# A change to a kernel

A Trainium2 kernel in Tile. Each change is traced through the code before it is run; then its result is given, and at the end why.

## The inputs

From the reference program:

~~~python
D_MODEL = 2048
BATCH = 1
SEQ = 256
DEPTH = 1
PLE_DIM = 256
D_FF = 5632
RET_HEADS = 8
RET_DK = 128
RET_DV = 256
RET_CHUNK = 128
RET_THETA = 10000.0
ATT_HEADS = 16
ATT_KV_HEADS = 4
ATT_DH = 64
WINDOW = 128
ATT_BLOCK = 128
ROPE_THETA = 500000.0
ROPE_DIMS = ATT_DH // 4
LN_EPS = 1e-5
GN_EPS = 1e-5
RET_QK = RET_HEADS * RET_DK
RET_V = RET_HEADS * RET_DV
ATT_Q = ATT_HEADS * ATT_DH
ATT_KV = ATT_KV_HEADS * ATT_DH
IN_SIZES = (RET_QK, RET_QK, RET_V, RET_V, ATT_Q, ATT_KV, ATT_KV, D_MODEL, D_MODEL)
D_IN = sum(IN_SIZES)
SPLIT_POINTS = tuple(int(v) for v in np.cumsum(IN_SIZES)[:-1])
kernel_name = "hybrid_retention_swa_sink_macaron_deepnorm"
_drawn_inputs = setup_inputs
def setup_inputs(seed: int = 0) -> dict:
    key = jax.random.key(seed)
    ks = jax.random.split(key, 20)
    f32 = jnp.float32
    beta = (8.0 * DEPTH) ** -0.25
    def nrm(k, shape, scale):
        return jax.random.normal(k, shape, f32) * scale
    x = jax.random.normal(ks[0], (BATCH, SEQ, D_MODEL), f32)
    p = jax.random.normal(ks[1], (DEPTH, BATCH, SEQ, PLE_DIM), f32)
    offset = jax.random.randint(ks[2], (BATCH, 1), 0, 4096, dtype=jnp.int32)
    positions = offset + jnp.arange(SEQ, dtype=jnp.int32)[None, :]
    ln_g = 1.0 + nrm(ks[3], (DEPTH, 4, D_MODEL), 0.02)
    ln_b = nrm(ks[4], (DEPTH, 4, D_MODEL), 0.02)
    w_ffn1_gu = nrm(ks[5], (DEPTH, D_MODEL, 2 * D_FF), D_MODEL ** -0.5)
    w_ffn1_down = nrm(ks[6], (DEPTH, D_FF, D_MODEL), beta * D_FF ** -0.5)
    w_in = nrm(ks[7], (DEPTH, D_MODEL, D_IN), D_MODEL ** -0.5)
    ret_gn_g = 1.0 + nrm(ks[8], (DEPTH, RET_V), 0.02)
    att_sinks = nrm(ks[9], (DEPTH, ATT_HEADS), 1.0)
    w_ret_out = nrm(ks[10], (DEPTH, RET_V, D_MODEL), RET_V ** -0.5)
    w_att_out = nrm(ks[11], (DEPTH, ATT_Q, D_MODEL), ATT_Q ** -0.5)
    w_mix_out = nrm(ks[12], (DEPTH, D_MODEL, D_MODEL), beta * D_MODEL ** -0.5)
    w_ffn2_gu = nrm(ks[13], (DEPTH, D_MODEL, 2 * D_FF), D_MODEL ** -0.5)
    w_ffn2_down = nrm(ks[14], (DEPTH, D_FF, D_MODEL), beta * D_FF ** -0.5)
    w_ple_gate = nrm(ks[15], (DEPTH, D_MODEL, D_MODEL), D_MODEL ** -0.5)
    w_ple_proj = nrm(ks[16], (DEPTH, PLE_DIM, D_MODEL), beta * PLE_DIM ** -0.5)
    return {"x": x, "p": p, "positions": positions, "ln_g": ln_g, "ln_b": ln_b,
            "w_ffn1_gu": w_ffn1_gu, "w_ffn1_down": w_ffn1_down, "w_in": w_in,
            "ret_gn_g": ret_gn_g, "att_sinks": att_sinks, "w_ret_out": w_ret_out,
            "w_att_out": w_att_out, "w_mix_out": w_mix_out, "w_ffn2_gu": w_ffn2_gu,
            "w_ffn2_down": w_ffn2_down, "w_ple_gate": w_ple_gate, "w_ple_proj": w_ple_proj}
def setup_inputs(seed=0):
    import zlib
    import numpy as np
    out = dict(_drawn_inputs(seed))
    spreads = {}
    factors = {}
    for name, (base, spread) in spreads.items():
        noise = np.random.default_rng([zlib.crc32(name.encode()), seed]).standard_normal(out[name].shape)
        drawn = base * np.exp(spread * noise) if base else spread * noise
        out[name] = __import__('jax').numpy.asarray(drawn.astype(out[name].dtype))
    for name, factor in factors.items():
        out[name] = (out[name] * factor).astype(out[name].dtype)
    return out
~~~

## The kernel

This version passes the check below. Parts that the changes do not touch are left out, as marked.

~~~python
from contextlib import ExitStack
import concourse.bass as bass
import concourse.tile as tile
from concourse import mybir
from concourse._compat import with_exitstack
from concourse.masks import make_identity
F32 = mybir.dt.float32
F32R = mybir.dt.float32r
I32 = mybir.dt.int32
U16 = mybir.dt.uint16
AF = mybir.ActivationFunctionType
ALU = mybir.AluOpType
PSUM = bass.MemoryType.PSUM
P = 128
S = 256
# ... lines 16 to 21 left out
LN_EPS = 1e-5
GN_EPS = 1e-5
KD = D // P
# ... lines 25 to 29 left out
FRONT_PAIRS = 3
# ... lines 31 to 35 left out
LATE = {"f1": 9, "f2": 6}
SEVEN_DOWN = (6, 7, 8, 9)
DOWN = {
    "f1": ("TTPTTPPSTSTSPSTSPSPSPP", "PTSTSTSPSPSPSPSPSPPPPP"),
    "f2": ("TTPTTPSTSTSPSTSPSPSPSP", "PTSTSTSPSPSPSPSPSPPPPP"),
# ... lines 41 to 48 left out
def layer(ctx: ExitStack, tc: tile.TileContext, io):
# ... lines 50 to 52 left out
    big = ctx.enter_context(tc.tile_pool(name="big", bufs=1))
    slots = ctx.enter_context(tc.tile_pool(name="slots", bufs=SLOTS))
    small = ctx.enter_context(tc.tile_pool(name="small", bufs=3))
    dram = ctx.enter_context(tc.tile_pool(name="dram", bufs=1, space=bass.MemoryType.DRAM))
# ... lines 57 to 59 left out
    def banks(name):
        return [bank(name + str(j)) for j in range(2)]
    def slot(shape, dt, name):
        return slots.tile(shape, dt, tag="slot", name=name)
    def half(name):
        return slot([P, 2, 256], F32, name)
    plan = []
    def chunk_of(key):
        name, at = key[0], key[1:]
# ... lines 69 to 80 left out
    class Chunk:
        def __init__(self, key, pieces=1, queue=None):
            src = chunk_of(key)
            self.key, self.paired = key, key[0].endswith("_gu") or key[0][-1] == "2"
            self.name = "_".join(map(str, key))
# ... lines 86 to 90 left out
        def make_hi(self):
            self.hi, self.lo = (slot(list(self.raw.shape), F32R, w + self.name) for w in "hl")
        def make_part(self, at):
            split(self.hi[:, :, at], self.lo[:, :, at], self.raw[:, :, at])
        def begin(self):
            self.hi = slot(list(self.raw.shape), F32R, "h" + self.name)
            act.copy(self.hi, self.raw)
        def end(self):
            self.lo = slot(list(self.raw.shape), F32R, "l" + self.name)
            dve.tensor_tensor(self.lo, self.raw, self.hi, ALU.subtract)
        def transfer(self):
            self.lo = slot(list(self.raw.shape), F32R, "l" + self.name)
            act.mul(self.lo, self.raw, -1.0)
            pool.dma_start(self.lo, self.raw.bitcast(F32R), accum_op=ALU.add)
# ... lines 105 to 110 left out
        def columns(self, kk):
            return self.of(self.hi, kk), self.of(self.lo, kk)
    class Unit:
        begun, begins, lead = False, 1, 1
    class Single(Unit):
# ... lines 116 to 118 left out
        def load(self, **how):
            self.chunk = Chunk(self.key, **how)
        def begin(self):
            self.chunk.begin()
        def make(self):
            self.chunk.end()
    class Transferred(Single):
        lead = 3
        def begin(self):
            self.chunk.transfer()
        def make(self):
            self.chunk.begin()
# ... lines 131 to 166 left out
    class Prepared(Seven):
        loads, makes, keeps, time = 6, 3, 7, 21
        def load(self):
# ... lines 170 to 173 left out
            for w, v in zip(("hu", "lu", "hv", "lv"), put_by_sums.pop(self.key)):
# ... lines 175 to 187 left out
    def sums_ahead(items, wait, every):
# ... lines 189 to 194 left out
        for j, (key, _) in enumerate(items):
            a, b = pairs.pop()
# ... lines 197 to 223 left out
    def fill(must=False):
        while True:
# ... lines 226 to 231 left out
            first = loaded[0] if loaded else plan[0] if plan else None
            queued += sum(u.time for u in loaded)
            if plan and queued < room["far"] and plan[0].loads + first.makes <= left:
                u = plan.pop(0)
# ... lines 236 to 245 left out
    def make_next():
        u = loaded.pop(0)
# ... lines 248 to 251 left out
        for j, v in enumerate(loaded[:3]):
# ... lines 253 to 256 left out
    def take(key):
        if not ready:
            fill(True)
        u = ready.pop(0)
        assert u.key == key, (u.key, key)
        return u
    def done(u):
        room["used"] -= u.keeps
        fill()
    def slots_for_weights(n, ahead=45, far=90):
        room.update(slots=n, ahead=ahead, far=far)
# ... lines 268 to 272 left out
    def run_side(n=1):
        for _ in range(n):
            if side:
                side.pop(0)()
        if lazy and next(lazy[0], "end") == "end":
            lazy.pop(0)
    def features_chunk(key, n_k, rhs, ps):
        c, chunks = key[-1], n_k // 4
        u = take(key)
        hi, lo = u.chunk.hi, u.chunk.lo
        def high(kk):
            k = 4 * c + kk
            for f in range(2):
                pe.matmul(
                    ps[f], hi[:, kk, f * P : (f + 1) * P], rhs(k),
                    start=k == 0, stop=k == n_k - 1,
                )
        def low(kk):
            k = 4 * c + kk
            for f in range(2):
                pe.matmul(
                    ps[f][:, :S], lo[:, kk, f * P : (f + 1) * P], rhs(k)[:, :S],
# ... lines 295 to 306 left out
        done(u)
        run_side()
    def features_out(groups, n_k, rhs, before=None):
        for c in range(n_k // 4):
            if before is not None:
                before(c)
            for key, ps in groups:
                features_chunk(key + (c,), n_k, rhs, ps)
    class Sum:
        def __init__(self, ap, n):
            self.ap, self.n, self.left = ap, n, n
        def add(self, left, right):
            (ah, al), (bh, bl) = left, right
            o = self.ap
            if len(bh.shape) == 3:
                o = o.rearrange("p (g n) -> p g n", g=2)
            first = self.left == self.n
            self.left -= 1
            pe.matmul(o, al, bh, start=first, stop=False)
            pe.matmul(o, ah, bh, start=False, stop=False)
            pe.matmul(o, ah, bl, start=False, stop=self.left == 0)
    def half_of(a, t):
        return tuple(x[:, t * P : (t + 1) * P] for x in a)
    def tokens_chunk(chunk, k0, lhs, sums, ts, kks=(0, 1)):
        for kk in kks:
            for t in ts:
                sums[t].add(half_of(lhs(k0 + kk), t), chunk.columns(kk))
    def tokens_out(key, n_k, lhs, ps, n=512, before=None):
        nk = 1024 // n
        sums = [Sum(ps[t][:, :n], n_k) for t in range(2)]
        for c in range(n_k // nk):
            if before is not None:
                before(c)
            u = take(key + (c,))
            tokens_chunk(u.chunk, c * nk, lhs, sums, (0, 1), range(nk))
            done(u)
            run_side()
    def block_units(units, keys):
        for kind, p in units:
            if kind in "PT":
                plan.extend((Transferred if kind == "T" and n else Single)(keys(n, p)) for n in range(2))
            else:
                plan.append((Seven if kind == "S" else Prepared)(keys(0, p), keys(1, p)))
    def block(name, units, keys, lhs, forms, sums, fold, before=None, extra=None):
        sevens = [p for kind, p in units if kind not in "PT"]
        if sevens:
            p1, p6, p7, q5 = (Sum(b, len(sevens)) for b in extra or seven_banks(name))
        for j, (kind, p) in enumerate(units):
            if before is not None:
                before(j)
            if kind in "PT":
                for n in range(2):
                    u = take(keys(n, p))
                    tokens_chunk(u.chunk, 2 * p, lhs, [sums[t][n] for t in range(2)], (0, 1))
                    done(u)
                    run_side()
                continue
            u = take(keys(0, p))
            a11, a12 = (half_of(lhs(2 * p + e), 0) for e in range(2))
            a22 = half_of(lhs(2 * p + 1), 1)
            f5, f6, f7, f3 = forms(p)
            q2, q3, q4 = sums[0][0], sums[0][1], sums[1][0]
            steps = [
                (p1, a11, u.b11), (q2, a12, u.b21), (q3, f3, u.b22), (q5, f5, u.t1),
                (p7, f7, u.t3), (p6, f6, u.t2), (q4, a22, u.t4),
            ]
            if p == sevens[-1]:
                steps = [steps[j] for j in (0, 3, 5, 4, 1, 2, 6)]
            for to, left, right in steps:
                to.add(left, right)
            done(u)
            run_side()
            if p == sevens[-1]:
                fold(p1.ap, p6.ap, p7.ap, q5.ap)
    def seven_banks(name):
        return [bank(f"{name}s{j}") for j in range(4)]
    def seven_forms(full, hi, lo):
        a11, a21 = (full[:, 0::2, t * P : (t + 1) * P] for t in range(2))
        a12, a22 = (full[:, 1::2, t * P : (t + 1) * P] for t in range(2))
        raw = slot([P, 8, P], F32, "sums")
        f5, f6, f7, f3 = (raw[:, 2 * j : 2 * j + 2, :] for j in range(4))
        dve.tensor_tensor(f5, a21, a22, ALU.subtract)
        dve.tensor_tensor(f7, a11, a21, ALU.subtract)
        dve.tensor_tensor(f6, f5, a11, ALU.subtract)
        dve.tensor_tensor(f3, a12, f6, ALU.add)
        act.copy(hi, raw)
        along(0, lambda: dve.tensor_tensor(lo, raw, hi, ALU.subtract))
        return lambda e: [(hi[:, 2 * j + e, :], lo[:, 2 * j + e, :]) for j in range(4)]
    def whole(parts, name):
        full = slot([P, 4, S], F32, name)
        n = 4 // len(parts)
        for j, v in enumerate(parts):
            dve.tensor_tensor(full[:, n * j : n * j + n], v[:, :, :S], v[:, :, S:], ALU.add)
        return full
    def forms_of(parts, name):
        hi, lo = (slot([P, 8, P], F32R, name + w) for w in "hl")
        return seven_forms(whole(parts, name + "w"), hi, lo)
    def units_of(order, sevens, ahead=()):
        sevens, ahead = list(sevens), list(ahead)
        plain = [p for p in range(KD // 2) if p not in sevens + ahead]
        of = {"S": sevens, "D": ahead, "P": plain, "T": plain}
        return [(kind, of[kind].pop(0)) for kind in order]
    def block_sums(ps, units, n_k):
        s = sum(kind == "S" for kind, p in units)
        return [[Sum(ps[t][n], n_k - (2 * s if t and n else s)) for n in range(2)] for t in range(2)]
    def seven_common(p1, p6, p7, q5):
        e, w = slot([P, 2, 512], F32, "eve"), slot([P, 2, 512], F32, "evw")
        act.copy(e[:, 0], p1)
        dve.tensor_tensor(w[:, 0], e[:, 0], p6, ALU.add)
        dve.tensor_tensor(e[:, 1], w[:, 0], p7, ALU.add)
        dve.tensor_tensor(w[:, 0], q5, w[:, 0], ALU.subtract)
        dve.tensor_tensor(w[:, 1], q5, e[:, 1], ALU.subtract)
        return e, w
    def plan_features(keys, n_k):
        for c in range(n_k // 4):
            for key in keys:
                plan.append(Single(key + (c,)))
    def plan_tokens(key, n_k, nk=2):
        for c in range(n_k // nk):
            plan.append(Single(key + (c,)))
    def paired_out(key, n_k, lhs, ps, before=None):
        sums = [Sum(ps[t], n_k) for t in range(2)]
        for c in range(n_k // 2):
            if before is not None and c % 2 == 0:
                before(c // 2)
            u = take(key + (c,))
            tokens_chunk(u.chunk, 2 * c, lhs, sums, (0, 1))
            done(u)
            run_side()
    def held_out(steps, lhs, sums, of_columns, first_done, between, calm=2):
        kept = []
        for j, (key, k0, n) in enumerate(steps):
            u = take(key)
            kept.append(u)
            tokens_chunk(u.chunk, k0, lhs, [sums[t][n] for t in range(2)], (0,))
# ... lines 442 to 446 left out
            run_side()
            of_columns(0, j)
        first_done()
        for j, (key, k0, n) in enumerate(steps):
            for kk in range(2):
                tokens_chunk(kept[j].chunk, k0, lhs, [sums[t][n] for t in range(2)], (1,), (kk,))
                between(2 * j + kk + 1)
            done(kept[j])
# ... lines 455 to 516 left out
        at = slice(k0 % 8 * P, (k0 % 8 + nk) * P)
# ... lines 518 to 520 left out
        at = slice(k0 % 8 * P, (k0 % 8 + nk) * P)
# ... lines 522 to 525 left out
    def ln_turn(y, t, i, new, k0, nk, keep=None):
# ... lines 527 to 530 left out
        if keep is not None:
            full = keep[:, k0 % 4 : k0 % 4 + nk, t * P : (t + 1) * P]
            act.copy(full, ps)
            ps = full
        dst = new[:, k0 : k0 + nk, :]
        split(dst[:, :, t * P : (t + 1) * P], dst[:, :, S + t * P : S + (t + 1) * P], ps)
    class Norm:
        def __init__(self, cols, sums, combine, y, stats, i, eps, keepers, away, put_off):
            self.cols, self.sums, self.combine, self.y, self.stats = cols, sums, combine, y, stats
            self.i, self.eps, self.away, self.put_off = i, eps, away, put_off
            self.keep = {g: slot([P, 4, S], F32, f"keep{i}{g}") for g in keepers}
# ... lines 542 to 547 left out
        def sums_behind(self):
            while self.behind:
                self.columns(1, self.behind.pop(0))
# ... lines 551 to 563 left out
        def turn(self, t, c):
            args = self.y, t, self.i, self.new
# ... lines 566 to 568 left out
            if c == 0:
                for k0 in (0, 2):
                    ln_turn(*args, k0, 2, self.keep.get(c))
            else:
                ln_turn(*args, 4 * c, 4, self.keep.get(c))
        def follow(self, n, events):
            while events and events[0][0] == n:
                what = events.pop(0)[1]
# ... lines 577 to 586 left out
                else:
                    self.turned.append(what)
                    self.turn(*what)
        def run(self, steps, lhs, events, blks=(), calm=2):
            self.vectors = vectors.pop()
            table_of(AF.Sqrt)
            self.new = big.tile([P, KD, 512], F32R, tag="ht", name=f"ht{self.i}")
            per = len(steps) // len(self.cols)
            self.turned, events = [], list(events)
            def of_columns(t, j):
                if (j + 1) % per == 0 and (t or j + 1 < len(steps)):
                    if t:
                        self.behind.append(j // per)
                    else:
                        self.columns(t, j // per)
            held_out(steps, lhs, self.sums, of_columns, lambda: self.normal(0), lambda n: self.follow(n, events), calm)
            if blks:
                put_by(blks, lambda n: self.follow(2 * len(steps) + n, events))
            assert not events
        def part(self):
            parts = words_of(self.y[3].rearrange("p t n -> p (t n)"), f"ln{self.i}")
# ... lines 608 to 616 stand in the diff
        def put_away(self):
            if self.away is not None:
                for c in range(4):
                    sync.dma_start(self.away[c], self.y[c])
        def first(self, steps, lhs, sums, events):
            kept, events = [], list(events)
            for j, (key, k0, n) in enumerate(steps):
                u = take(key)
                kept.append(u)
                tokens_chunk(u.chunk, k0, lhs, [sums[t][n] for t in range(2)], (0,))
                fill()
                self.follow(j + 1, events)
            for j, (key, k0, n) in enumerate(steps):
                tokens_chunk(kept[j].chunk, k0, lhs, [sums[t][n] for t in range(2)], (1,))
                done(kept[j])
                self.follow(len(steps) + j + 1, events)
            assert not events and len(set(self.turned)) == 6
            self.put_away()
            table_of(AF.Silu if self.i < 2 else AF.Sigmoid)
    def block_stats(stats, y, col):
        for t in range(2):
# ... lines 638 to 649 left out
    def make_for_norm():
        if p_raws:
            raw, pt = p_raws.pop(), slot([P, 2, 512], F32R, "pt")
            split(pt[:, :, :S], pt[:, :, S:], raw)
            p_parts.append(pt)
    def put_by(blks, between):
        pt = p_parts.pop()
        lhs = lambda k: (pt[:, k, :S], pt[:, k, S:])
        done_blks = []
        for j, blk in enumerate(blks):
            u = take(("w_pp", blk, 0))
            ps = banks(f"pp{blk}")
            sums = [Sum(b, 2) for b in ps]
            for t in range(2):
                tokens_chunk(u.chunk, 0, lhs, sums, (t,))
                if t:
                    done(u)
                between(2 * j + t + 1)
            done_blks.append((blk, ps))
        for blk, ps in done_blks:
# ... lines 670 to 694 left out
    rows = {i: [dram.tile([P, 2, 512], F32, name=f"y{i}{c}") for c in range(4)] for i in range(2)}
# ... lines 696 to 730 left out
    def gu_units(name, j):
        if j == 0:
            return [("P", p) for p in range(KD // 2)]
        if name == "f2" and j in AHEAD:
            if j > 4:
                return units_of("PSDSSDSP", SEVEN, AHEAD[j])
            return units_of(*(("PPSDSDSP", SEVEN[:3]) if j % 2 else ("PPSSDSSP", SEVEN)), AHEAD[j])
        return units_of("PTSSTSST" if j >= LATE[name] else "PTSSPSST", SEVEN)
    def gu_keys(name, j):
        return lambda n, p: (name + "_gu", j, n, p)
    def down_units(name):
        n_held = HELD_PAIRS[name == "f2"]
        sevens = [2 * g + e for g in SEVEN_DOWN for e in range(2)]
        def ordered(kinds):
# ... lines 745 to 747 left out
            return [(kind, of[kind].pop(0)) for kind in kinds]
# ... lines 749 to 752 left out
    def plan_ffn(name):
        for j in range(KF // 4):
            block_units(gu_units(name, j), gu_keys(name, j))
        first, second, held = down_units(name)
        block_units(first, down_keys(name, 0))
        block_units(second, down_keys(name, 1))
        plan.extend(Single(down_keys(name, 1)(n, p)) for n in range(2) for p in held)
    def along(n, job):
        while len(side) <= n:
            side.append(idle)
        at = side[n]
        side[n] = job if at is idle else lambda: (at(), job())
# ... lines 765 to 771 left out
    def turn_words(parts, name):
        n = 2 * parts.shape[2] // P
        turns = slot([P, n, P], U16, name + "t")
        sync.dma_start_transpose(turns, parts.rearrange("p w n -> p (w n)"))
        return turns
    def join_words(raw, turns):
        words = raw.bitcast(U16).rearrange("p k (t n w) -> p w k t n", t=2, w=2)
        turns = turns.rearrange("p (w t k) n -> p w k t n", w=2, t=2)
        for w in range(2):
            act.copy(words[:, w], turns[:, w])
    def ffn(name, i, ht, norm, keep, residual, keepers, away):
        if i == 0:
            slots_for_weights(9)
        rhs = lambda k: (ht[:, k, :S], ht[:, k, S:])
        raws = []
        made = {}
        def forms(p):
            return made[p // 2](p % 2)
# ... lines 790 to 792 left out
        def turn(j, parts):
            turns = turn_words(parts, f"{name}{j}")
            later(4, lambda: join(j, turns))
        def join(j, turns):
            raw = slot([P, 4, S], F32, f"{name}a{j}")
            raws.append(raw)
            join_words(raw, turns)
        acts = {}
        def convert(g):
            hi, lo = (slot([P, 4, S], F32R, f"{name}a{w}{g}") for w in "hl")
            act.copy(hi, raws[g])
            along(0, lambda: dve.tensor_tensor(lo, raws[g], hi, ALU.subtract))
            acts[g] = hi, lo
        for j in range(KF // 4):
            extra = seven_banks(f"{name}{j}") if j and j % 2 == 0 else None
            pg, pu = banks(f"{name}g{j}"), banks(f"{name}u{j}")
# ... lines 809 to 815 left out
            sums = [[Sum((pg, pu)[n][t], n_of[t, n]) for n in range(2)] for t in range(2)]
            got = []
            if norm is not None and j == 0:
                front, units = units[:FRONT_PAIRS], units[FRONT_PAIRS:]
                steps = [(gu_keys(name, 0)(n, p), 2 * p, n) for _, p in front for n in range(2)]
                norm.first(steps, rhs, sums, (
                    (3, (1, 0)), (5, "more"), (5, (1, 1)), (7, (0, 2)), (8, (1, 2)), (9, "part"), (10, "go"),
                ))
                slots_for_weights(24)
            def before(u, j=j, offset=KD // 2 - len(units)):
                u += offset
                if j == 0 and norm is None and u % 2 == 0:
                    first_chunk(u // 2)
                    if u == 6:
                        slots_for_weights(24)
                    if u == 2:
                        load_constants()
                if j == 0 and u == 7:
                    for g in sorted({p // 2 for p in SEVEN}):
                        hi, lo = (slot([P, 8, P], F32R, f"{name}f{w}{g}") for w in "hl")
                        made[g] = seven_forms(keep[g], hi, lo)
                    if name == "f2":
                        g = AHEAD[1][0] // 2
                        made[g] = forms_of([ht[:, 4 * g : 4 * g + 4, :]], f"{name}f{g}")
                if name == "f2" and j in AHEAD and u == 0:
                    slots_for_weights(AHEAD_SLOTS - j)
                if j == KF // 4 - 1 and u in (4, 6):
                    convert(u // 2 - 2)
            block(f"{name}{j}", units, gu_keys(name, j), rhs, forms, sums, lambda *a: got.extend(seven_common(*a)), before, extra)
            if got:
                g, v = got
                for x, ps in ((g, pg), (v, pu)):
# ... lines 848 to 851 left out
            else:
                v = slot([P, 2, 512], F32, f"{name}v{j}")
                for t in range(2):
                    act.activation(v[:, t], pg[t], AF.Silu)
# ... lines 856 to 859 left out
        def others(n, ahead=45):
            slots_for_weights(SLOTS - 4 - n - (2 if lazy else 0), ahead, max(90, ahead + 12))
        lhs = lambda k: tuple(a[:, k % 4, :] for a in acts[k // 4])
        y = {}
        space = big.tile([P, 2 * len(SEVEN_DOWN), 8, P], F32R, tag="ht", name=name + "forms")
        made = {}
        first, second, held = down_units(name)
        n_of = {}
        for b, units in enumerate((first, second + [("P", p) for p in held])):
            s = sum(kind == "S" for kind, p in units)
            n_of[b] = {(t, n): KF - (2 * s if t and n else s) for t in range(2) for n in range(2)}
        def fold(b):
            def f(*a):
                e, w = seven_common(*a)
# ... lines 874 to 876 left out
        def before_unit(u):
            others(KF // 4 + 2 + sum(v <= u for v in CONVERT_AT) + (2 if u >= 10 else 0))
            if u in FORMS_AT:
                at = FORMS_AT.index(u)
                made[SEVEN_DOWN[at]] = seven_forms(raws[SEVEN_DOWN[at]], space[:, 2 * at], space[:, 2 * at + 1])
# ... lines 882 to 885 left out
        pn = [banks(f"{name}d{n}") for n in range(2)]
        sums = [[Sum(pn[n][t], n_of[0][t, n]) for n in range(2)] for t in range(2)]
        block(f"{name}d0", first, down_keys(name, 0), lhs, forms, sums, fold(0), before_unit)
# ... lines 889 to 891 left out
        for n in range(2):
            along(8 + 4 * n, lambda n=n: block_stats(stats, y, n))
        last_ahead = 136
        last = {}
        for at, (kind, p) in enumerate(second + [("P", p) for p in held]):
# ... lines 897 to 908 left out
        pt_ = [banks(f"{name}e{t}") for t in range(2)]
        sums = [[Sum(pt_[t][n], n_of[1][t, n]) for n in range(2)] for t in range(2)]
        block(f"{name}d1", second, down_keys(name, 1), lhs, forms, sums, fold(1), before_unit)
        slots_for_weights(27, last_ahead, last_ahead + 24)
# ... lines 913 to 915 left out
        norm = Norm((2, 3), sums, combine, y, stats, i, 4 * LN_EPS, keepers, away, (0, 3))
        if i < 2:
            events = ((8, (0, 0)), (10, (0, 1)), (11, (0, 2)), (12, "make"), (12, "make"), (12, "sums"))
            norm.run(steps, lhs, events, (0, 1), 4)
        else:
            norm.run(steps, lhs, ((9, (0, 0)), (11, (0, 1))))
        return norm
    def joined(ps, name, dst=None):
        lo = half(name + "lo")
        v = half(name + "v") if dst is None else dst
        for f in range(2):
            act.copy(lo[:, f], ps[f][:, S:])
            dve.tensor_tensor(v[:, f], ps[f][:, :S], lo[:, f], ALU.add)
# ... lines 929 to 939 left out
    GATE_UNITS = units_of("PPSSPSSP", (0, 1, 2, 3))
    RET_UNITS = units_of("PPPSPSPP", (0, 1))
    VALUE_UNITS = units_of("PPSSPSSP", (0, 1, 2, 3))
# ... lines 943 to 946 left out
    def plan_mixers():
        block_units([("P", p) for p in range(KD // 2)], outer_keys)
        block_units(VALUE_UNITS, value_keys)
        for grp in range(8):
            plan_features([("w_in_f", grp)], KD)
        for grp in range(8, 16, 2):
            plan_tokens(("w_in_f2", grp), KD)
        plan_tokens(("w_av",), KD, nk=4)
        for grp in (20, 16, 17, 18, 19):
            plan_features([("w_in_f", grp)], KD)
        for grp in range(21, 29, 2):
            plan_tokens(("w_in_f2", grp), KD)
        for b in range(2):
            block_units(GATE_UNITS, gate_keys(b))
        for j in range(0, 8, 2):
            plan_tokens(("w_att2", j), KD // 2)
        for b in range(2):
            block_units(RET_UNITS, ret_keys(b))
        for blk in range(4):
            plan_tokens(("w_mix", blk), KD)
# ... lines 967 to 971 left out
    def mixers(ht, norm, residual, keepers, away):
# ... lines 973 to 980 left out
        made = {}
        forms = lambda p: made[p // 2](p % 2)
        def mixer_block(name, units, keys, lhs):
            ps = [banks(name + w) for w in "ab"]
            got = []
            block(name, units, keys, lhs, forms, block_sums(ps, units, KD), lambda *a: got.extend(seven_common(*a)))
            for n in range(2):
                for t in range(2):
                    dve.tensor_tensor(got[n][:, t], got[n][:, t], ps[t][n], ALU.add)
            return got
        def values(blk, ps):
            hi, lo = (slot([P, 2, 512], F32R, f"rv{w}{blk}") for w in "hl")
            if isinstance(ps, list):
                for t in range(2):
                    split(hi[:, t], lo[:, t], ps[t])
            else:
                split(hi, lo, ps)
            rv[blk] = hi, lo
        ps = [banks("rv0"), banks("rv3")]
        sums = [[Sum(ps[n][t], KD) for n in range(2)] for t in range(2)]
        norm.first([(outer_keys(n, p), 2 * p, n) for p in range(FRONT_PAIRS) for n in range(2)], rhs, sums, (
            (5, (1, 0)), (6, (1, 1)), (8, (1, 2)), (8, "more"), (9, "part"), (10, "go"),
        ))
        slots_for_weights(24)
        for p in range(FRONT_PAIRS, KD // 2):
            if p in (4, 6):
                g = p // 2 - 2
                made[g] = forms_of([ht[:, 4 * g : 4 * g + 4, :]], f"rvf{g}")
            for n in range(2):
                u = take(outer_keys(n, p))
                tokens_chunk(u.chunk, 2 * p, rhs, [sums[t][n] for t in range(2)], (0, 1))
                done(u)
                run_side()
        for n in range(2):
            values(3 * n, ps[n])
        ahead = [(gu_keys("f2", j)(0, p), gu_keys("f2", j)(1, p)) for j in AHEAD for p in AHEAD[j]]
        slots_for_weights(22)
        for n, v in enumerate(mixer_block("rvs", VALUE_UNITS, value_keys, rhs)):
            values(1 + n, v)
        made.clear()
        slots_for_weights(14)
# ... lines 1022 to 1027 left out
        for grp in range(8):
            ps = banks(f"rqk{grp}")
# ... lines 1030 to 1037 left out
        keep = {}
        def ret1(h):
            def f():
# ... lines 1041 to 1048 left out
                keep["w", h] = s
            return f
        def ret1b(h):
            def f():
                s, parts = keep.pop(("w", h)), slot([P, 2, 384], F32R, f"rsp{h}")
                split(parts[:, 0], parts[:, 1], s)
                keep["s", h] = parts
            return f
        def ret2(h):
            def f():
                s = keep.pop(("s", h))
# ... lines 1060 to 1074 left out
                keep["m", h] = ps, mv
            return f
        def ret2b(h):
            def f():
                ps, mv = keep.pop(("m", h))
# ... lines 1080 to 1086 left out
                keep["o", h] = o
            return f
        def ret2c(h):
            def f():
                o = keep["o", h]
                dve.tensor_tensor(o, o, gate_v[h], ALU.mult)
            return f
        def ret3(h):
            def f():
                parts = slot([P, 2, 1024], U16, f"rw{h}")
                for e in range(2):
                    o = keep.pop(("o", h + e)).rearrange("p t n -> p (t n)").bitcast(U16)
# ... lines 1099 to 1101 left out
                along(3, lambda: ret3b(h, parts))
            return f
        def ret3b(h, parts):
            turns = turn_words(parts, f"r{h}").rearrange("p (w h t e) n -> p h w e t n", w=2, h=2, t=2)
            raw = slot([P, 2, 2, S], F32, f"rraw{h}")
            def join(e):
                words = raw[:, e].bitcast(U16).rearrange("p e (t n w) -> p w e t n", t=2, w=2)
                for w in range(2):
                    act.copy(words[:, w], turns[:, e, w])
            along(4, lambda: join(0))
            along(5, lambda: (join(1), ret3c(h, raw[:, 0])))
            along(6, lambda: ret3c(h + 1, raw[:, 1]))
        def ret3c(h, x):
            ret_t[h] = slot([P, 2, 512], F32R, f"rett{h}")
            for e in range(2):
                gk = gn[:, 2 * h + e : 2 * h + e + 1]
                hi, lo = ret_t[h][:, e, :S], ret_t[h][:, e, S:]
                act.mul(hi, x[:, e], gk)
                dve.scalar_tensor_tensor(lo, x[:, e], gk, hi, ALU.mult, ALU.subtract)
        both = lambda a, b: lambda: (a(), b())
        def two_heads(h, at=0):
# ... lines 1123 to 1126 left out
            for j, step in enumerate(steps):
                along(at + j, step)
        two_heads(0)
        lazy.append(sums_ahead(ahead[2:5], 2, 3))
        for h in range(0, HR, 2):
            ps = banks(f"rg{h}")
# ... lines 1133 to 1139 left out
            along(0, ret2c(h))
            along(1, ret2c(h + 1))
            along(2, ret3(h))
# ... lines 1143 to 1146 left out
        ps = banks("av")
# ... lines 1148 to 1150 left out
        def attention_features(grp):
            j = grp - 16
            ps = banks(f"aqk{j}")
# ... lines 1154 to 1160 left out
        def att1(m):
            def f():
                c = m // 4
                q, k = aq[c][:, m % 4, :], akv[:, c, :]
                ps = banks(f"as{m}")
# ... lines 1166 to 1182 left out
                keep["a", m] = s, nm, es
            return f
        def att1b(m):
            def f():
                s, nm, es = keep["a", m]
# ... lines 1188 to 1195 left out
                keep["b", m] = sm
            return f
        def att1c(m):
            def f():
                (s, nm, es), sm = keep.pop(("a", m)), keep.pop(("b", m))
# ... lines 1201 to 1206 left out
                keep["p", m] = s
            return f
        def att2(m):
            def f():
                s = keep.pop(("p", m))
                keep["w", m] = words_of(s.rearrange("p e n -> p (e n)"), f"a{m}")
            return f
        def att2b(m):
            def f():
                keep["t", m] = turn_words(keep.pop(("w", m)), f"a{m}")
            return f
        def att2c(m):
            def f():
                turns = keep.pop(("t", m)).rearrange("p (w k) n -> p w (k n)", w=2)
                pt = slot([P, 2, 384], F32, f"apt{m}")
                words = pt.rearrange("p e n -> p (e n)").bitcast(U16).rearrange("p (n w) -> p w n", w=2)
                for w in range(2):
                    act.copy(words[:, w], turns[:, w])
                keep["pt", m] = pt
            return f
        def att3(m):
            def f():
                pt = keep.pop(("pt", m))
                c = m // 4
                ps = banks(f"ao{m}")
# ... lines 1232 to 1245 left out
        at = [[] for _ in range(40)]
# ... lines 1247 to 1249 left out
        side.extend((lambda jobs=jobs: [f() for f in jobs]) for jobs in at)
        for grp in (18, 19):
            attention_features(grp)
        slots_for_weights(14)
        lazy.append(sums_ahead(ahead[5:7], 0, 2))
        sig = []
        for j in range(4):
            if j == 3:
                slots_for_weights(18)
            def before(c, j=j):
                if c == 0 and j >= 2:
                    g = j - 2
                    made[g] = forms_of([ht[:, 4 * g : 4 * g + 4, :]], f"gaf{g}")
            ps = banks(f"gt{j}")
            paired_out(("w_in_f2", 21 + 2 * j), KD, rhs, ps, before)
# ... lines 1265 to 1268 left out
        slots_for_weights(22)
# ... lines 1270 to 1284 left out
        def by_words(n):
            parts = words_of(sig[n].rearrange("p t n -> p (t n)"), f"mx{n}")
            along(3, lambda: by_turns(n, parts))
        def by_turns(n, parts):
            turns = turn_words(parts, f"mx{n}")
            raw = slot([P, 4, S], F32, f"mxraw{n}")
            along(4, lambda: join_words(raw, turns))
            along(5, lambda: [mixed(raw[:, e : e + 2]) for e in (0, 2)])
# ... lines 1293 to 1296 left out
        slots_for_weights(14)
        lazy.append(sums_ahead(ahead[7:8], 0, 2))
        for j in range(4):
            v = sig[4 + j]
            act.activation(v, v, AF.Sigmoid)
            pa = banks(f"ma{j}")
# ... lines 1303 to 1305 left out
            if j == 1:
                made[0] = forms_of(ret_t[:2], "mrf")
                slots_for_weights(20)
        for b in range(2):
# ... lines 1310 to 1316 left out
            if b == 0:
                for n in range(2):
                    along(1 + n, lambda n=n: by_words(n))
                continue
            side.append(idle)
            side.extend(lambda v=v, kk=kk: turned(v, kk) for v in sig[2 * b : 2 * b + 2] for kk in (0, 2))
# ... lines 1323 to 1325 left out
        lhs = lambda k: of_pairs(mix_t, k)
        slots_for_weights(16)
        lazy.append(sums_ahead(ahead[8:], 3, 2))
        for blk in range(3):
            if blk == 2:
                load_for_norm(1)
            ps = banks(f"mo{blk}")
            y[blk] = load_columns(residual, blk, "mixy")
            tokens_out(("w_mix", blk), KD, lhs, ps)
            for t in range(2):
                dve.scalar_tensor_tensor(y[blk][:, t], y[blk][:, t], ALPHA, ps[t], ALU.mult, ALU.add)
            block_stats(stats, y, blk)
        y[3] = load_columns(residual, 3, "mixy")
        ps = banks("mo3")
        sums = [[Sum(ps[t], KD)] for t in range(2)]
        make_for_norm()
        first = KD // 2 - HELD_MIX
        slots_for_weights(26, 112, 160)
        for c in range(first):
            u = take(("w_mix", 3, c))
            tokens_chunk(u.chunk, 2 * c, lhs, [sums[t][0] for t in range(2)], (0, 1))
            done(u)
            run_side()
        steps = [(("w_mix", 3, c), 2 * c, 0) for c in range(first, KD // 2)]
# ... lines 1350 to 1355 stand in the diff
            sl = y[blk][:, t]
            n = 512 // pieces
            for at in (slice(j * n, j * n + n) for j in range(pieces)):
                act.activation(sg[:, t, at], ps[:, at], AF.Sigmoid)
            for at in (slice(j * n, j * n + n) for j in range(pieces)):
                dve.tensor_tensor(sg[:, t, at], sg[:, t, at], pp[blk][:, t, at], ALU.mult)
            dve.scalar_tensor_tensor(sl, sl, ALPHA, sg[:, t], ALU.mult, ALU.add)
            dve.bn_stats(stats[:, t, blk, :], sl)
        def first_half(mv, rstd):
            for c in range(4):
                ln_normal(y, 0, mv, rstd, g, b, 4 * c, 4)
                sync.dma_start(io["out"][0, :P, c * 512 : c * 512 + 512], y[c][:, 0])
        vectors_by_row, scaled = {}, {}
        def rows_of_vectors():
            for c0, n in ((0, 1024), (1024, 512)):
                raw = slot([P, n], F32, f"lnraw{c0}")
                pool.memset(raw[:96], 0.0)
                for j, name in enumerate(("ln_b", "ln_g")):
                    for at in (0, 32, 64):
                        sync.dma_start(raw[at + j : at + j + 1], io[name][0, 3:4, c0 : c0 + n])
                v = slot([P, n], F32R, f"lnrow{c0}")
# ... lines 1377 to 1386 left out
        def last_half():
# ... lines 1388 to 1396 left out
            finish(3, pgs[1], sg, 1, 2)
# ... lines 1398 to 1405 left out
            pe.transpose(pt[:96, :P], two_rows, ident)
            busy(BUSY[1])
            st = small.tile([96, P], F32R, tag="plnst", bufs=1, name="plnst")
            act.copy(st, pt[:96, :P])
            last, at = y[3][:, 1], slice(512, 1024)
            out = io["out"][0, P : 2 * P]
            dve.scalar_tensor_tensor(last, last, mv[:, 0:1], g[1][:, at], ALU.subtract, ALU.mult)
            dve.tensor_tensor(st[64:96], pt[64:96, :P], st[64:96], ALU.subtract)
            for blk in range(3):
                pe.matmul(ps[blk], st[:66], vectors_by_row[blk], start=False, stop=True)
            for c in (0, 256):
                piece = last[:, c : c + 256]
                dve.scalar_tensor_tensor(piece, piece, rstd, b[1][:, 512 + c : 768 + c], ALU.mult, ALU.add)
                sync.dma_start(out[:, 1536 + c : 1792 + c], piece)
            for blk in range(3):
                sl = y[blk][:, 1]
                if blk != 1:
                    act.mul(sl, ps[blk], rstd)
                else:
                    dve.tensor_scalar(sl, ps[blk], rstd, None, ALU.mult)
                sync.dma_start(out[:, blk * 512 : blk * 512 + 512], sl)
# ... lines 1427 to 1448 stand in the diff
        pool.memset(two_rows, 0.0)
        ident_r = small.tile([P, P], F32R, tag="identr", bufs=1, name="identr")
        act.copy(ident_r, ident)
        along(4, rows_of_vectors)
        along(5, lambda: scale(0))
        along(7, lambda: scale(1))
        for blk in range(2, 4):
            pgs = banks(f"pg{blk}")
            sums = [Sum(b, KD) for b in pgs]
            sg = slot([P, 2, 512], F32, f"sg{blk}")
            key = ("w_pg", blk)
            if blk < 3:
                for c in range(KD // 2):
                    u = take(key + (c,))
                    tokens_chunk(u.chunk, 2 * c, lhs, sums, (0, 1))
                    done(u)
                    run_side()
                finish(blk, pgs[0], sg, 0)
                later(1, lambda blk=blk, pgs=pgs, sg=sg: finish(blk, pgs[1], sg, 1))
                later(6, lambda: scale(2))
                continue
            def first_done():
                finish(3, pgs[0], sg, 0)
                first_half(*ln_stats(stats[:, 0], 3, 0, LN_EPS))
            steps = [(key + (c,), 2 * c, 0) for c in range(KD // 2)]
            held_out(steps, lhs, [[s] for s in sums], lambda t, j: None, first_done, lambda n: None, 0)
# ... lines 1475 to 1482 left out
    def load_x_chunk(c):
        raw = slot([P, 4, S], F32, f"xraw{c}")
# ... lines 1485 to 1490 left out
        for at in parts:
            sync.dma_start(raw[:, at], io["xT"][c][:, at])
        for queue in (act, sync):
            u = plan.pop(0)
            u.load(pieces=2, queue=queue)
            u.chunk.make_hi()
            room["used"] += u.keeps
            ready.append(u)
        first, second = (u.chunk for u in ready)
        split_x(c, parts[0])
        first.make_part(first.parts[0])
        split_x(c, parts[1])
        first.make_part(first.parts[1])
        for at in second.parts:
            second.make_part(at)
        split_x(c, parts[2])
    def split_x(c, at):
        to = ht[:, 4 * c : 4 * c + 4, :][:, at]
        split(to[:, :, :S], to[:, :, S:], x_parts[c][:, at])
    def warm_up():
        ps = bank("warm")
        for _ in range(WARM):
            pe.transpose(ps[:, :P], ident, ident)
    with tc.manual_schedule():
        dve.memset(warm, 0.0)
        for eps, v in roots.items():
            dve.memset(v, 4.0 * eps)
        act.activation(warm, warm, AF.Silu)
        plan_ffn("f1")
        plan.extend(Single(("w_pp", blk, 0)) for blk in range(2))
# ... lines 1521 to 1534 stand in the diff
    import numpy as np
    import concourse.bacc as bacc
    from concourse.bass_utils import run_bass_kernel_spmd
    a = {k: np.asarray(v) for k, v in inputs.items()}
    put = np.ascontiguousarray
    def by_columns(w, n_k):
        k, n = w.shape
        return put(w.reshape(k // 512, 4, 128, n // 256, 256).transpose(3, 0, 2, 1, 4))
    def by_tokens(w, n=512):
        k, cols = w.shape
        nk = 1024 // n
        return put(w.reshape(k // (128 * nk), nk, 128, cols // n, n).transpose(3, 0, 2, 1, 4))
    def gu(w):
        return put(
            w.reshape(4, 4, 128, 2, FF // 256, 256).transpose(4, 3, 0, 2, 1, 5)
        )
    w_in = a["w_in"][0]
    rq, rk, rv, rg, aq, ak, av, gr, ga = np.split(
        w_in, np.cumsum([HR * DK, HR * DK, HR * DV, HR * DV, HA * DH, HKV * DH, HKV * DH, D]), axis=1
    )
# ... lines 1555 to 1581 left out
    arrays = {
# ... lines 1583 to 1604 left out
        "w_pg": by_tokens(a["w_ple_gate"][0]),
# ... lines 1606 to 1618 left out
~~~

## The check

Each version is built for the chip and then run in the instruction-level simulator with its race detector on. The run must end, and the outputs must be finite and agree with the reference within bounds. A version can fail by a data race, a semaphore race, a deadlock, NaN or inf, wrong values, a read of memory that it has not written, or a refusal by the build. The simulator fills memory that was never written with NaN and refuses most reads of bytes that still belong to an earlier tile. Tile gives a tile its slot at its first write; tiles of one tag take their slots in the order in which the code first writes them, while other ready work may be reordered; a deadlock over slots is found when the kernel is built. The race detector takes semaphore waits and drains, with what follows from them, as order. Queue order serves between TensorE's matmuls and transposes, except in the row-tile case below; on another engine it does not order a compute instruction's write after an earlier compute instruction's read, whatever the distance. It also counts as data races, when nothing orders them, two engines on one PSUM bank and 32-partition quadrant, reads included; two matmuls from different row tiles of one tiling mode into one bank and quadrant; and two Pool instructions in which different Q7 cores both read or both write the same 16 partitions, the cores being counted from each operand's start partition. A wait on an engine's compute instruction covers its earlier compute instructions. Most reads of SBUF or PSUM bytes last written under another tensor's name are refused, padding included.

## Change 1, to the kernel above

~~~diff
--- before.py
+++ after.py
@@ -608,9 +608,11 @@
             along(0, lambda: self.go_over(parts))
         def go_over(self, parts):
             turns = turn_words(parts, f"ln{self.i}")
-            along(2, lambda: self.join(turns))
+            along(1 if self.i == 2 else 2, lambda: self.join(turns))
         def join(self, turns):
             raw = slot([P, 4, S], F32, f"lnraw{self.i}")
+            if self.i == 2:
+                self.keep[3] = raw
             join_words(raw, turns)
             act.copy(self.new[:, 12:, :S], raw)
             along(0, lambda: dve.tensor_tensor(self.new[:, 12:, S:], raw, self.new[:, 12:, :S], ALU.subtract))
@@ -1350,6 +1352,12 @@
         norm = Norm((3,), sums, combine, y, stats, 1, LN_EPS, keepers, away, (0, 2))
         norm.run(steps, lhs, ((8, (0, 0)), (10, (0, 1)), (10, "sums"), (11, "make"), (12, "make")), (2, 3), 4)
         return norm
+    EMBED_UNITS = units_of("TTTTSSTS", (4, 5, 6))
+    embed_keys = lambda n, p: ("w_pg", n, p)
+    def plan_embedding():
+        block_units(EMBED_UNITS, embed_keys)
+        for blk in range(2, 4):
+            plan.extend((Transferred if c % 2 else Single)(("w_pg", blk, c)) for c in range(KD // 2))
     def embedding(ht, norm, y):
         stats = small.tile([P, 2, 4, 6], F32, tag="stats", name="plst", bufs=1)
         def finish(blk, ps, sg, t, pieces=1):
@@ -1427,22 +1435,32 @@
         lhs = lambda k: (ht[:, k, :S], ht[:, k, S:])
         for j in range(4):
             pp[j] = load_columns(pp, j, "ppr")
-        pair = [banks(f"pg{blk}") for blk in range(2)]
-        sums = [[Sum(pair[n][t], KD) for n in range(2)] for t in range(2)]
+        pair = [banks(f"pg{t}") for t in range(2)]
+        sums = block_sums(pair, EMBED_UNITS, KD)
         steps = [(("w_pg", n, p), 2 * p, n) for p in range(FRONT_PAIRS) for n in range(2)]
         norm.first(steps, lhs, sums, (
             (1, (0, 2)), (1, "sums"), (5, (1, 0)), (6, (1, 1)), (7, (1, 2)), (7, "more"), (8, "part"), (10, "go"),
         ))
+        slots_for_weights(20)
+        made, got = {}, []
+        def make_forms(c):
+            hi, lo = (slot([P, 8, P], F32R, f"pgf{w}{c}") for w in "hl")
+            made[c] = seven_forms(norm.keep.pop(c), hi, lo)
+        def before(u):
+            if EMBED_UNITS[FRONT_PAIRS + u][1] == 6:
+                make_forms(3)
+        make_forms(2)
+        block(
+            "pg", EMBED_UNITS[FRONT_PAIRS:], embed_keys, lhs, lambda p: made[p // 2](p % 2), sums,
+            lambda *a: got.extend(seven_common(*a)), before,
+        )
+        made.clear()
         slots_for_weights(24)
-        for p in range(FRONT_PAIRS, KD // 2):
-            for n in range(2):
-                u = take(("w_pg", n, p))
-                tokens_chunk(u.chunk, 2 * p, lhs, [sums[t][n] for t in range(2)], (0, 1))
-                done(u)
-                run_side()
-        sgs = [slot([P, 2, 512], F32, f"sg{blk}") for blk in range(2)]
-        for at, (blk, t) in enumerate(((0, 0), (1, 0), (0, 1), (1, 1))):
-            along(at, lambda blk=blk, t=t: finish(blk, pair[blk][t], sgs[blk], t))
+        def gated(n, t):
+            dve.tensor_tensor(got[n][:, t], got[n][:, t], pair[t][n], ALU.add)
+            finish(n, got[n][:, t], got[n], t)
+        for at, (n, t) in enumerate(((0, 0), (1, 0), (0, 1), (1, 1))):
+            along(at, lambda n=n, t=t: gated(n, t))
         run_side()
         g, b = ln_vectors(3)
         two_rows = small.tile([P, 96], F32, tag="plnm", bufs=1, name="plnm")
@@ -1521,14 +1539,12 @@
         plan_mixers()
         plan.extend(Single(("w_pp", blk, 0)) for blk in range(2, 4))
         plan_ffn("f2")
-        block_units([("P", p) for p in range(KD // 2)], lambda n, p: ("w_pg", n, p))
-        for blk in range(2, 4):
-            plan_tokens(("w_pg", blk), KD)
+        plan_embedding()
         kept = sorted({p // 2 for p in SEVEN})
         warm_up()
         norm = ffn("f1", 0, ht, None, x_parts, x_columns, (), rows[0])
         norm = mixers(norm.new, norm, rows[0], kept, rows[1])
-        norm = ffn("f2", 2, norm.new, norm, norm.keep, rows[1], (), None)
+        norm = ffn("f2", 2, norm.new, norm, norm.keep, rows[1], (2,), None)
         embedding(norm.new, norm, norm.y)
         assert not (plan or loaded or ready or side or lazy) and not room["used"]
 def kernel(**inputs):
~~~

### Trace

1. The diff, in order.
 - `join` is registered at side index 1 rather than 2 when `self.i == 2`, and its F32 `raw` [P,4,S] becomes `keep[3]`.
 - `EMBED_UNITS`, `embed_keys` and `plan_embedding` are new; they order the `w_pg` weight units.
 - In `embedding`, `pair` is indexed by token half, and the sums come from `block_sums`.
 - `make_forms` (tag "slot", hi/lo [P,8,P] F32R), `before`, and a `block` call with four extra banks replace the plain loop.
 - `gated` adds PSUM into `got` and calls `finish` in place.
 - The plan calls `plan_embedding`; the f2 ffn gets keepers `(2,)`.

2. Unit order. `units_of("TTTTSSTS", (4, 5, 6))` gives plain = [0,1,2,3,7], which P and T share. The list is T0, T1, T2, T3, S4, S5, T7, S6. `EMBED_UNITS[FRONT_PAIRS:]` with 3 is T3, S4, S5, T7, S6, at u = 0..4. Do the takes match the plan? The six front keys run p = 0..2 with n inside, the order `block_units` plans; then (0,3), (1,3), the Seven units and p = 7 follow in the same order. The tail `w_pg` blocks 2 and 3 have keys `key + (c,)` for c = 0..7, again in order. The takes agree, given that a Seven's key is its first key, as `take(keys(0, p))` in the shared `block` requires.

3. Do the accumulation counts close? s = 3, KD = 16. `sums[0][0]`, `[0][1]` and `[1][0]` expect 13; five plain units give 10 adds and three sevens give 3. `sums[1][1]` expects 16 - 6 = 10 and gets 10. p1, p6, p7 and q5 expect `len(sevens)` = 3 and get 3. The front steps index `sums[t][n]`, consistent with `pair[t][n]`. Starts and stops are right.

4. PSUM space. `pair` holds four banks and `seven_banks("pg")` four, eight in total, which is all that the Trainium skill's PSUM page gives per partition. Whether `warm` or transpose banks rotate behind these depends on `bank`, whose lines are left out. `mixer_block` uses the same four plus four.

5. Is `keep[2]` filled? The keeper tile is written by `ln_turn` for c = 2, t = 0 at event 1 and t = 1 at event 7 of `norm.first`. `k0 % 4 = 0` covers all four k tiles, 8..11. `make_forms(2)` comes after `first`, so both halves are written. p = 4 and 5 index `made[2](0)` and `made[2](1)`, which are k 8,9 and 10,11. Correct.

6. Is `keep[3]` there in time? "part" registers `go_over`; the line behind "go" is left out, and `go_over` must run before `join` can be registered. Taking "go" as one `run_side`, the list is then [idle, join]. T3 runs the side twice: the first pass is index 0, the second is `join`, which sets `keep[3]` and registers the ht low half at index 0. S4's `run_side` writes that low half. S5 makes the fourth pass. T7 reads k = 14, 15 of ht after both halves exist. `keep.pop(3)` at u = 4 finds its tile, and S6 needs k = 12, 13, which are rows 0 and 1 of `raw`. This part is ordered.

7. When are the forms' low halves written? `seven_forms` ends with `act.copy(hi, raw)` followed by `along(0, lambda: dve.tensor_tensor(lo, raw, hi, ALU.subtract))`. The high half is issued at once, the low half only at the next `run_side`. For `make_forms(2)` the next `run_side` is the one after T3's n = 0, and S4 reads them two passes later. That closes for group 2.

8. Group 3. `before(u)` tests `EMBED_UNITS[FRONT_PAIRS + u][1] == 6`. Trips: u=0 gives 3, u=1 gives 4, u=2 gives 5, u=3 gives 7, u=4 gives 6. It fires only at u = 4, the S6 unit itself. `block` then goes: `before(j)`; `u = take(keys(0, p))`; `forms(p)`; the seven `to.add(left, right)`; `done(u)`; `run_side()`. Does anything pop `side` between `before` and the adds? `take` calls at most `fill`, and the printed parts of `fill` and `make_next` handle `loaded` and `plan`, not `side`. So the subtract stays queued until after S6's matmuls.

9. What S6 reads. As p equals `sevens[-1]`, the order is p1, q5, p6, p7, q2, q3, q4. p1 uses ht and is sound. The second, `(q5, f5, u.t1)`, runs `pe.matmul(o, al, bh, ...)` with `al = lo[:, 0, :]` of `pgfl3`. No instruction has written that tile yet: its only writer is the queued lambda. Tile orders accesses by the order in which the code issues them, so this read has no producer to wait on. The high half is written, the low half is not.

10. Could other calls have the same shape harmlessly? In ffn, forms are made at u = 7 of j = 0, a plain unit with two side passes before the next block's sevens; in mixers, `forms_of` at p = 4 and 6 precedes plain units. Each has a pass between. Here T7 passed its two calls before `make_forms(3)` ran, so none remains.

11. Remaining places. `gated` has one PSUM input and an SBUF one on VectorE, which is legal, and `finish` applies Sigmoid in place on SBUF. `got` has the [n][:, t] layout that `mixer_block` uses. `Transferred` chunks accumulate by a Pool-issued DMA, the engine that the Trainium skill's DMA page requires for accumulate.

12. Weighing. Counts, keys, keepers and `join` close. The fault of steps 8 and 9 is fixed by trace order and occurs on every schedule: TensorE reads the low parts of group 3's forms before their first write. The expected failure is a read of never-written memory, with a build-time refusal of the unplaced tile as the less likely form.

Verdict before the run: it reads memory that it has not written, or goes out of bounds (chance of passing: 4 in 100).

### Result

The version read memory that it had not written, or went out of bounds.

~~~text
RuntimeError: Attempt to read data for sbuf tensor pgfl3_19443 (id: 3806) accessed memory that's potentially conflicting with
  - hvw_pg_0_5_19257 (line 63, id: 3772)
~~~

## Trying a fix

Steps 8 and 9 found it. `pgfl3` is the `lo` tile of `make_forms(3)`, and its bytes still belong to `hvw_pg_0_5`, a weight tile of unit S5, because S6 reads it before the queued subtract writes it. A side pass must come between; calling before T7 supplies two.

~~~diff
--- before.py
+++ after.py
@@ -1448,5 +1448,5 @@
             made[c] = seven_forms(norm.keep.pop(c), hi, lo)
         def before(u):
-            if EMBED_UNITS[FRONT_PAIRS + u][1] == 6:
+            if EMBED_UNITS[FRONT_PAIRS + u][1] == 7:
                 make_forms(3)
         make_forms(2)
~~~

The test now fires at u = 3, so T7's first `run_side` issues the subtract before S6. T3, S4 and S5 give four passes before it, enough for `join` to have set `keep[3]`, with or without a pass in "go". The forms hold two slots one unit longer, next to T7's weights; the slot total rests on left-out lines. That, or a fault in the unreached tail, such as `gated`, is the remaining risk. Chance of passing: 80 in 100.

The patched version passed the check.

The run confirms that T7's two side passes between `make_forms(3)` and S6 are enough, the first of which issues the subtract, and that build and slots hold; a chip was not tried. The patch cures the fault: the subtract now has its place before the matmuls that read it. It gives up no part of the change; the forms of group 3 are only made one unit earlier. `make_forms(2)` already has T3's two passes and needs no mending. That `join` is early enough whatever "go" does was a guess at left-out lines, which the run bears out for the line as it stands.

## Why change 1 failed

The deciding rule is Tile's: program order fixes which write a read sees, so a write traced after the read cannot supply it. Before the change, the plain loop in `embedding` used no forms. The only queued subtract that the printed lines show for its matmuls was that of `join` for the low half of `ht`, and it was issued before the units that read it. A chip would be harmed (not run): TensorE would take another tile's bytes as the low parts.

The trace in hindsight. Steps 8 and 9 decided it, and they hold. One statement of step 12 is false. Step 12: "a read of never-written memory"; the tile `pgfl3` had no write, but its bytes had been written under the name of an earlier weight tile. Step 7's "two passes later" holds only when counted from `make_forms(2)`; from the pass that issues the subtract there is one more pass before S4. The counts recompute: 13, 13, 13 and 10 adds, 3 for each extra sum, and eight banks. Step 4 rested on the left-out `bank`, step 6 on a guess at "go", and step 8 on partly printed `fill` and `make_next`; the message bears out the last. The patched version, which differs only in the compared number, settles the build, PSUM and `join` doubts for the check.

To carry over. When a helper queues part of its output with `along`, count the `run_side()` calls between the helper and the first instruction that reads that part; a job queued with `along(n, ...)` is issued by call n + 1. In `block` as it stands, making the forms in `before` of the consuming unit itself leaves none.
